# A change to a kernel

A Trainium2 kernel in raw Bass. Each change is traced through the code before it is run; then its result is given, and at the end why.

## The inputs

From the reference program:

~~~python
D_MODEL = 1024
BATCH = 1
SEQ = 512
DEPTH = 1
N_META = 16
D_MIX = D_MODEL
D_SC = D_MIX // 2
D_CF = D_MIX - D_SC
N_GROUPS_SC = 8
N_GROUPS_CF = 8
SC_WIDTH = 3
CF_WIDTH = 31
D_IN = 3 * D_SC + 2 * D_CF
PEER_HEADS = 8
PEER_N_KEYS = 128
PEER_N_EXPERTS = PEER_N_KEYS * PEER_N_KEYS
PEER_D_KEY = 256
PEER_D_HALF = PEER_D_KEY // 2
PEER_TOPK = 16
PEER_CHUNK = 256
EPS = 1e-6
FFN_HIDDEN = 2816
FFN_RESIDUAL_WEIGHT = 0.5
MLA_HEADS = 8
MLA_NOPE_DIM = 64
MLA_ROPE_DIM = 32
MLA_V_DIM = 64
Q_LORA_RANK = 192
KV_LORA_RANK = 128
ROPE_THETA = 10000.0
MAX_POS_OFFSET = 1024
FOX_HEADS = 8
FOX_HEAD_DIM = 64
FOX_WIDTH = FOX_HEADS * FOX_HEAD_DIM
FOX_BF_MIN = 1.0
FOX_BF_MAX = 6.0
MLA_WIDTH = MLA_HEADS * MLA_V_DIM
Q_BLOCK = 128
RMS_EPS = 1e-6
IN_SPLIT_SIZES = (Q_LORA_RANK, KV_LORA_RANK, MLA_ROPE_DIM,
                  FOX_WIDTH, FOX_WIDTH, FOX_WIDTH, FOX_HEADS,
                  D_MODEL, D_MODEL)
IN_WIDTH = sum(IN_SPLIT_SIZES)
_drawn_inputs = setup_inputs
def setup_inputs(seed=0):
    out = dict(first_inputs(seed))
    for name, value in second_inputs(seed + 1).items():
        if name != "x":
            out[name + "_2"] = value
    return out
def setup_inputs(seed=0):
    import zlib
    import numpy as np
    out = dict(_drawn_inputs(seed))
    spreads = {}
    factors = {'cf_ln_b': 2.936,
     'out_norm_g_sc': 3.05,
     'out_norm_g_cf': 2.974,
     'norm_ffn_g': 2.762,
     'ffn1_norm_2': 6.613,
     'mix_norm_2': 8.0,
     'mla_q_lat_norm_2': 8.0,
     'mla_kv_lat_norm_2': 8.0,
     'mla_q_nope_gain_2': 8.0,
     'mla_q_rope_gain_2': 8.0,
     'mla_k_nope_gain_2': 8.0,
     'mla_k_rope_gain_2': 8.0,
     'fox_q_gain_2': 8.0,
     'fox_k_gain_2': 8.0,
     'b_gate_2': 38.303,
     'ffn2_norm_2': 19.834}
    for name, (base, spread) in spreads.items():
        noise = np.random.default_rng([zlib.crc32(name.encode()), seed]).standard_normal(out[name].shape)
        drawn = base * np.exp(spread * noise) if base else spread * noise
        out[name] = __import__('jax').numpy.asarray(drawn.astype(out[name].dtype))
    for name, factor in factors.items():
        out[name] = (out[name] * factor).astype(out[name].dtype)
    return out
~~~

## The kernel

This version passes the check below. Parts that the changes do not touch are left out, as marked.

~~~python
from contextlib import ExitStack
import numpy as np
import concourse.bass as bass
from concourse import mybir
P = 128
F = mybir.dt.float32
U = mybir.dt.uint32
I32 = mybir.dt.int32
R = mybir.dt.float32r
BF = mybir.dt.bfloat16
ALU = mybir.AluOpType
ACT = mybir.ActivationFunctionType
X = mybir.AxisListType.X
EPS = 1e-6
D = 1024
NT = 4
# ... lines 17 to 53 left out
    return key[0] in SPLIT_NAMES or key[0] in SPLIT_LATE and key[2] == "B"
class Chunk:
    def __init__(self, i, key, n, s):
        self.i, self.key, self.n, self.slot, self.landed, self.s = i, key, n, i % 3, 16 * (i // 3 + 1), s
W = {}
SPLITS = []
for _i, (_key, _n) in enumerate(ORDER):
    W[_key] = Chunk(_i, _key, _n, len(SPLITS) if is_split(_key) else None)
# ... lines 62 to 64 left out
NPAIR = 7
PAIRS = 512
HALF = 256
# ... lines 68 to 78 left out
ON_PE = [i < HALF + 8 and not (i < 128 and i % 4 == 3) for i in range(PAIRS)]
# ... lines 80 to 84 left out
UP_TO = [(sum(ON_PE[:i]), i - sum(ON_PE[:i])) for i in range(PAIRS + 1)]
class Use:
    def __init__(self, bank, before, nth, after, when):
        self.bank, self.before, self.nth, self.after, self.when = bank, before, nth, after, when
# ... lines 89 to 91 left out
    def add(self, stage, banks, us=0.0, told=True):
# ... lines 93 to 98 left out
    def ring(self, stage, n, us=0.0):
# ... lines 100 to 106 left out
CALLS = [(0, 0, 1), (1, 0, 1)] + [(h, 0, NT) for h in range(2, 8)] + [(0, 1, NT), (1, 1, NT)]
# ... lines 108 to 111 left out
    for stage, n in (("norm0", 10), ("cf", 16), ("sc", 16), ("bg", 4)):
# ... lines 113 to 142 left out
        for stage, n, us in (("norm_m", 4, 1.5), ("lat", 2, 5.0), ("fq", 2, 7.0), ("ratem", x == "B", 0.0), ("fk", 2, 7.0),
                             ("cum", 1, 3.0), ("fv", 2, 7.0), ("tfq", 4, 1.0), ("tfk", 4, 2.0), ("tlat", 2, 1.0)):
# ... lines 145 to 157 left out
        for stage, n, us in (("br", 16, 1.8), ("wo", 4, 7.0)):
# ... lines 159 to 163 left out
    for key, _ in ORDER:
# ... lines 165 to 169 left out
        elif name in ("wq", "wr"):
            ends[key] = ("q", 2 * CALL_KEYS.index(key) + 1)
        elif name in ("f1", "f2"):
            ends[key] = ("up" + name[1] + p, c)
        elif name in ("d1", "d2") and c % 6 == 5:
# ... lines 175 to 179 left out
        elif name in ("qb", "kvb"):
# ... lines 181 to 206 left out
def program(nc, x, meta, wts, uv, rows, cols, pos, ident, tri, mask, out):
    with ExitStack() as ctx:
# ... lines 209 to 212 left out
        B = plan_banks().uses
# ... lines 214 to 216 left out
        resid = sb("resid", [P, NT, D])
# ... lines 218 to 220 left out
        idt = sb("idt", [P, P])
# ... lines 222 to 232 left out
        RAW = NA - 3 * 2048
        LOW = RAW - 2 * 4096
        def ar(name, off, n, dt=F):
            assert off + n <= NA
            return nc.alloc_sbuf_tensor_at(name, [P, n], dt, offset=base + 4 * off)[:]
# ... lines 238 to 240 left out
        def col(name, i, rows_=P):
            a, n = COLS[name]
            return colt[0:rows_, a + i:a + i + 1]
# ... lines 244 to 249 left out
        w_hi, w_lo, w_used = sem("weights_rounded"), sem("weights_split"), sem("weights_used")
# ... lines 251 to 253 left out
        v_step, s_step = sem("vector_step"), sem("scalar_step")
# ... lines 255 to 262 left out
        ft_hi, ft_lo, h_hi, h_lo = sem("rows_rounded"), sem("rows_split"), sem("hidden_rounded"), sem("hidden_split")
# ... lines 264 to 269 left out
        x2_done = sem("x2_done")
        fin_sq, fin_ms, fin_rs = sem("final_squared"), sem("final_mean"), sem("final_rate")
        added, silud = sem("row_added"), sem("hidden_silu")
# ... lines 273 to 281 left out
        sig_done = sem("gates_sigmoid")
# ... lines 283 to 303 left out
        MISC, CHAIN, PAIR = 2048, 3584, RAW - 2048 * NPAIR
        S = ar("scores", PAIR - 8192, 8192).rearrange("p (t g n) -> p t g n", t=4, g=16)
# ... lines 306 to 330 left out
        LAYER = CHAIN + 6144
# ... lines 332 to 357 left out
        SIGS = {x: [ar(f"sig{x}{i}", LAYER + a, 256 * n) for i, (a, n) in enumerate(places)]
                for x, places in (("A", ((12544, 2), (3072, 4), (6144, 10))), ("B", ((9728, 4), (3072, 2), (6144, 10))))}
        SIG = {x: [s[:, a:a + 256] for s in pieces for a in range(0, s.shape[1], 256)] for x, pieces in SIGS.items()}
        MT = ar("mt", LAYER, 2048).rearrange("p (k t) -> p k t", k=8)
        def parted(name, hi, lo, k):
            return [ar(f"{name}_{x}", a, k * HALF, R).rearrange("p (k t) -> p k t", k=k) for x, a in (("hi", hi), ("lo", lo))]
        FT2, H2 = parted("ft", LAYER, 0, 8), parted("hidden", LAYER + 2048, PAIR, 22)
        YFT2, YMT2 = parted("yft", LAYER + 10752, MISC + 512, 4), parted("ymt", LAYER + 2048, PAIR, 4)
# ... lines 366 to 372 stand in the diff
        assert LAYER + 14080 + HALF <= PAIR
        LF, LA, LB, CC = (small(32).rearrange("p (t h) -> p t h", t=4) for _ in range(4))
# ... lines 375 to 377 left out
        qs, qi_, qr_ = small(12), small(12), small(12)
# ... lines 379 to 385 left out
        def halves_of(s, k, kt, sl, n=2048):
            w = half(s)[:, :, 0:n].rearrange("p s (k n) -> p s k n", k=k)
            return w[:, 0, kt, sl], w[:, 1, kt, sl]
        NORMS = {0: 0, "hn": 5, "1A": 9, "mA": 11, "2A": 13, "1B": 15, "mB": 17, "2B": 19}
        FINAL = 21
        T0 = {"A": 0, "B": 2}
# ... lines 392 to 402 left out
        def taken(e, stage, n):
            b = B[stage, n]
            e.wait_ge(outs[b.bank], b.after)
        def row_used(e, i):
            if ON_PE[i]:
                e.wait_ge(v_used, UP_TO[i + 1][0])
            else:
                e.wait_ge(added, UP_TO[i + 1][1])
# ... lines 411 to 416 stand in the diff
            def chunk(c):
                if c.i >= 3:
                    was = W[ORDER[c.i - 3][0]]
                    if was.s is not None:
                        e.wait_ge(w_lo, 2 * was.s + 2)
                    else:
                        through(e, was.key)
# ... lines 424 to 426 left out
            e.dma_start(resid[:, 0, :], x[0:P, :]).then_inc(x_in[0], 16)
            e.dma_start(idt[:], ident[0]).then_inc(const_in, 16)
            e.dma_start(colt[:], cols).then_inc(const_in, 16)
            for t in range(1, NT):
                e.dma_start(resid[:, t, :], x[t * P:(t + 1) * P, :]).then_inc(x_in[t], 16)
# ... lines 432 to 452 left out
        def products(e):
            def mm(o, a, b, start, stop):
                return e.matmul(o, a, b, start=start, stop=stop)
            def mm3(o, a, b, start, stop):
                mm(o, a[0], b[0], start, False)
                mm(o, a[0], b[1], False, False)
                return mm(o, a[1], b[0], False, stop)
            def fresh(stage, n):
                b = B[stage, n]
                if b.before:
                    e.wait_ge(outs[b.bank], b.before)
                return bank[b.bank], full[b.bank]
            def turned_rows(k, stage, i, src, n=P):
                e.wait_ge(n_row, NORMS[k] + i + 1)
                for q in range(2):
                    o, done = fresh(stage, 2 * i + q)
                    for j in range(4):
                        kt = 4 * q + j
# ... lines 471 to 549 left out
            def scores_in_steps(c):
                h, a, b_ = CALLS[c]
# ... lines 552 to 603 left out
            def piece(key, k):
                c = W[key]
                if c.s is None:
                    e.wait_ge(w_in[c.slot], c.landed)
                    w = wbufs[c.slot][:, 0:c.n].rearrange("p (k n) -> p k n", k=k)
                    return lambda kt, sl: w[:, kt, sl]
                e.wait_ge(w_lo, 2 * c.s + 2)
                return lambda kt, sl: halves_of(c.s, k, kt, sl, c.n)
            def either(whole, halves, p):
                if p == "A":
                    return lambda kt, sl: whole[:, kt, sl]
# ... lines 615 to 621 stand in the diff
                order += [(m, i) for i in range(2) for m in range(cut, len(pieces))]
                for m, i in order:
                    key, nk = pieces[m]
                    w, kt0 = piece(key, nk), sum(n for _, n in pieces[:m])
                    if kt0 == 0:
                        fresh(stage, n0 + i)
                    for k_ in range(nk):
                        kt = kt0 + k_
                        if ready:
                            ready(i, kt)
                        ins = by(bank[use[i].bank][:, 0:width], lhs(kt, slice(i * P, (i + 1) * P)),
                                 w(k_, slice(0, width)), kt == 0, kt == total - 1)
                    if m == len(pieces) - 1:
# ... lines 635 to 661 stand in the diff
                for i in range(2):
                    ins = mm(o[:, i * P:(i + 1) * P], ones1[:], rate_on[i], True, True)
                ins.then_inc(done, 1)
# ... lines 665 to 699 stand in the diff
                    for j in range(4):
                        ins = e.transpose(o[0:n, j * P:(j + 1) * P], src[:, 4 * q + j, :], idt[:])
                    ins.then_inc(done, 1)
            def chain(p):
                t0, nth = T0[p], NTH[p]
# ... lines 705 to 715 stand in the diff
                rows_times("fk" + p, 0, [(("fqkv", 2, p), 4), (("fqkv", 3, p), 4)], ft)
                o, done = fresh("cum" + p, 0)
# ... lines 718 to 731 left out
                for i in range(2):
# ... lines 733 to 735 left out
                    e.transpose(o[:, 2 * P:3 * P], LAT[:, i, 192:320], idt[:]).then_inc(done, 1)
                attention(p, ft)
                for c in range(4):
# ... lines 739 to 743 left out
                    for j in range(4):
                        o, done = fresh("br" + p, 4 * c + j)
                        for kt in range(4):
                            ins = by(o[:, 0:HALF], w(kt, slice(j * P, (j + 1) * P)), yt(kt, slice(0, HALF)), kt == 0,
                                     kt == 3)
                        ins.then_inc(done, 1)
# ... lines 750 to 756 stand in the diff
                if n in (0, 11):
                    i = n // 11
                    sl, w = slice(i * P, (i + 1) * P), piece(("qb", 0, p), 2)
                    taken(e, "tlat" + p, i)
                    for h in range(2):
                        o, done = fresh(stage, PREP["q", i] + h)
                        mm(o[:, 0:384], QLT[:, 0, sl], w(0, slice(h * 384, (h + 1) * 384)), True, False)
                        mm(o[:, 0:384], QLT[0:64, 1, sl], w(1, slice(h * 384, (h + 1) * 384))[0:64], False, True).then_inc(done, 1)
                if n in (3, 14):
                    i = n // 14
                    sl, w = slice(i * P, (i + 1) * P), piece(("kvb", 0, p), 1)
                    for h in range(2):
                        o, done = fresh(stage, PREP["k", i] + h)
                        mm(o[:], KLT[:, sl], w(0, slice(h * 512, (h + 1) * 512)), True, True).then_inc(done, 1)
# ... lines 771 to 776 left out
            def attention(p, ft):
                t0, nth = T0[p], NTH[p]
                def gate(c, j):
# ... lines 780 to 844 left out
        def vector(e):
# ... lines 846 to 848 left out
            def tt(o, a, b, op):
                return e.tensor_tensor(o, a, b, op)
# ... lines 851 to 858 left out
            def turned_out(k, stage, i, gname, dst, tmps, n, off):
                ga = COLS[gname][0]
                for q in range(2):
# ... lines 862 to 864 left out
                    gv = colt[:, ga + 4 * q:ga + 4 * q + 4].unsqueeze(2).to_broadcast([P, 4, n])
# ... lines 866 to 868 left out
                for q in range(2):
                    tv = tmps[q].rearrange("p (j n) -> p j n", j=4)[:, :, 0:n]
                    e.wait_ge(n_hi, 2 * i + q + 1)
                    sl = (slice(None), slice(4 * q, 4 * q + 4), slice(off, off + n))
                    tt(dst[:, 1][sl], tv, dst[:, 0][sl].bitcast(F), ALU.subtract).then_inc(n_lo, 1)
            def split(s, steps=(0, 1)):
                if s is not None:
                    c = SPLITS[s]
                    for m in steps:
                        cut = slice(m * c.n // 2, (m + 1) * c.n // 2)
                        e.wait_ge(w_hi, 2 * s + m + 1)
                        tt(half(s)[:, 1, cut], wbufs[c.slot][:, cut], half(s)[:, 0, cut].bitcast(F),
                           ALU.subtract).then_inc(w_lo, 1)
            def norm(k, stage, gname, dst, tmps, sizes):
# ... lines 883 to 999 left out
            def normed_in(k, gname):
# ... lines 1001 to 1005 left out
                for n in range(4):
                    i, q = divmod(n, 2)
                    yield when(stage, n)
# ... lines 1009 to 1027 stand in the diff
                ts(hrs[:, 2 * (k[0] == "2"):2 * (k[0] == "2") + 2], nrs[:, c:c + 2], 0.5, None, ALU.mult).then_inc(rates_ok, 1)
            def four(a):
                return a.rearrange("p (j n) -> p j n", j=4)
            def hidden_rest(f, c):
                e.wait_ge(h_hi, 22 * (f - 1) + c + 1)
                tt(H2[1][:, c, :], fsg[c % 4], H2[0][:, c, :].bitcast(F), ALU.subtract).then_inc(h_lo, 1)
            def ffn(f, p):
# ... lines 1035 to 1038 left out
                for c in range(22):
# ... lines 1040 to 1042 left out
                    tt(H[:, c, :], fsg[c % 4], o[:, HALF:2 * HALF], ALU.mult).then_inc(out_, 1)
                    if f == 1:
                        positions(c)
                for h in range(2):
                    for i in range(2):
                        yield when(f"down{f}{p}", 2 * h + i)
# ... lines 1049 to 1054 stand in the diff
                    o, out_ = filled(e, up, c)
                    e.wait_ge(silud, 44 + 22 * (f - 1) + c + 1)
                    tt(fsg[c % 4], fsg[c % 4], o[:, HALF:2 * HALF], ALU.mult).then_inc(out_, 1)
                taken(e, f"rate{f}B", 0)
                for c in range(22):
                    o, _ = filled(e, up, c)
                    tt(fsg[c % 4], o[:, 0:HALF], RATE[str(f)], ALU.mult).then_inc(h_scaled, 1)
# ... lines 1062 to 1069 left out
                for q in range(5):
                    split(after((f"d{f}", q, "B")))
                for i in range(2):
# ... lines 1073 to 1078 stand in the diff
            def turned_angle(shift):
                ts(KI, ANG, 1.0 / TWO_PI, shift, ALU.mult, ALU.add).then_inc(v_step, vs_.up())
                mine()
                ts(KI, KI, MAGIC, None, ALU.add).then_inc(v_step, vs_.up())
                mine()
                ts(KI, KI, MAGIC, None, ALU.subtract).then_inc(v_step, vs_.up())
# ... lines 1085 to 1116 left out
            def head_means(parts, tmp, src):
                tt(tmp, src, src, ALU.mult).then_inc(v_step, vs_.up())
                mine()
                for a, b_ in parts:
                    ss, _, _ = place(heads[0] + parts.index((a, b_)))
                    e.tensor_reduce(ss, tmp[:, :, a:b_], X, ALU.add).then_inc(v_step, vs_.up())
                mine()
                for a, b_ in parts:
                    ss, q, _ = place(heads[0])
# ... lines 1126 to 1144 left out
            def rope(dst, src, k, tables, tmp):
                c1, s1, c2, s2 = (x.unsqueeze(1).to_broadcast([P, k, 16]) for x in tables)
                a, b_, c_, d_ = (tmp[:, i * k * 16:(i + 1) * k * 16].rearrange("p (h n) -> p h n", h=k)
# ... lines 1148 to 1188 left out
            def attention(p):
                t0, nth = T0[p], NTH[p]
                for n in range(38):
# ... lines 1192 to 1211 left out
                    if p == "B" and n >= 6 and (n - 6) % 8 == 7:
                        r = (n - 6) // 8
                        hi, lo = (x[:, :, r % 2 * P:(r % 2 + 1) * P] for x in (YFT2 if r < 2 else YMT2))
                        o, out_ = filled(e, "fin" + p, r)
                        e.wait_ge(yt_hi, r + 1)
                        tt(lo, four(o[:]), hi.bitcast(F), ALU.subtract).then_inc(out_, 1)
# ... lines 1218 to 1229 left out
            def chain(p):
                t0, nth = T0[p], NTH[p]
                two = slice(t0, t0 + 2)
                yield from ffn(1, p)
                if p == "A":
# ... lines 1235 to 1247 stand in the diff
                split(after(("lat", 0, p)))
                for i in range(2):
# ... lines 1250 to 1252 left out
                split(after(("lat", 1, p)))
# ... lines 1254 to 1258 left out
                for k, n in ((t0, 192), (4 + t0, 128), (8 + t0, 32)):
                    ts(qi_[:, k:k + 2], qs[:, k:k + 2], 1.0 / n, EPS, ALU.mult, ALU.add).then_inc(lat_ms, 1)
# ... lines 1261 to 1267 left out
                tt(LF[:, two], LF[:, two], LB[:, two], ALU.subtract).then_inc(c_made, 1)
# ... lines 1269 to 1309 left out
                for c in range(4):
                    for j in range(4):
# ... lines 1312 to 1315 left out
                        e.wait_ge(sig_done, 3 if p == "A" else 4 + 4 * c + j)
                        tt(sg, sg, o[:, 0:HALF], ALU.mult).then_inc(out_, 1)
                    split(after(("br", c, p)))
                    if c % 2:
                        for j in range(4):
# ... lines 1321 to 1323 left out
                            if p == "A":
                                tt(MT[:, n, :], SIG[p][n], SIG[p][8 + n], ALU.add).then_inc(m_add, 1)
                            else:
                                tt(SIG[p][n], SIG[p][n], SIG[p][8 + n], ALU.add).then_inc(mt_sum, 1)
                        for n in range(4 * (c // 2), 4 * (c // 2) + 4 if p == "B" else 0):
                            e.wait_ge(mt_hi, n + 1)
                            tt(MT2[1][:, n, :], SIG[p][n], MT2[0][:, n, :].bitcast(F), ALU.subtract).then_inc(m_add, 1)
                for h in range(2 if p == "A" else 1):
                    split(after(("wo", 2 * h, p)))
                    for i in range(2):
                        yield when("wo" + p, 2 * h + i)
# ... lines 1335 to 1347 stand in the diff
                    halved_rates("2B")
                    split(after(("wo", 3, p)), (1,))
                yield from ffn(2, p)
# ... lines 1351 to 1507 left out
        def scalar(e):
            ss = Count()
            def act(o, i, f, **kw):
                return e.activation(o, i, f, **kw)
# ... lines 1512 to 1525 left out
            def norm(k, stage, dst, tmps, rowbuf, sq, srcs, ready, mid):
# ... lines 1527 to 1607 left out
            act(warm, warm, ACT.Sqrt).then_inc(s_step, ss.up())
            taken(e, "var", 0)
            act(rstd, rstd, ACT.Sqrt).then_inc(rt_wide, 1)
            e.wait_ge(s_step, ss.n)
            act(warm, warm, ACT.Silu).then_inc(s_step, ss.up())
            for ct in range(4):
                e.wait_ge(nrm, ct + 1)
                act(accs[ct], accs[ct], ACT.Silu, scale=col("ln_g", ct), bias=col("ln_b", ct)).then_inc(silu_cf, 1)
# ... lines 1616 to 1619 left out
            def normed(k, p, ready):
                stage = "norm" + k if k[0] != "m" else "norm_" + k
                t0 = T0[p]
                for i in range(2):
                    yield when(stage, 0) - 9.0
                    ready(i)
                    squared(k, i, resid[:, t0 + i, :], frow[i])
                for i in range(2):
                    yield when(stage, 0) - 6.0
# ... lines 1629 to 1640 stand in the diff
                    e.wait_ge(n_rs, c + 1)
                    if k[0] != "m":
                        e.wait_ge(rates_ok, 1 + (k[0] == "2"))
                    act(rate_on[i], idt[:], ACT.Copy, scale=nrs[:, c:c + 1]).then_inc(rate_diag, 1)
            def rates_in(k):
                o, out_ = filled(e, "rate" + k + "B", 0)
                act(RATE[k], o[:, 0:HALF], ACT.Copy).then_inc(out_, 1)
            def hidden_first(f, c):
                taken(e, f"up{f}B", c)
                act(H2[0][:, c, :], fsg[c % 4], ACT.Copy).then_inc(h_hi, 1)
            def ffn(f, p, ready):
# ... lines 1652 to 1655 left out
                for c in range(22):
                    yield when(f"up{f}{p}", c)
                    if p == "A":
# ... lines 1659 to 1661 left out
                        act(fsg[c % 4], o[:, 0:HALF], ACT.Silu).then_inc(silud, 1)
# ... lines 1663 to 1671 left out
                        act(COS if c == 6 else SIN, RR, ACT.Sin).then_inc(sined, 1)
                if p == "B":
# ... lines 1674 to 1679 stand in the diff
                for i in range(2):
                    yield when(which + p, i)
                    o, out_ = filled(e, which + p, i)
                    act((FQ if which == "fq" else FK)[:, i, :, 0:64], o[:].rearrange("p (h n) -> p h n", h=8),
                        ACT.Copy, scale=rate_of(p, i)).then_inc(out_, 1)
            def heads_out(stage, n0, n, dst, i, gain):
                for q in range(2):
                    o, out_ = filled(e, stage, n0 + q)
                    act(dst[0:n, 4 * q:4 * q + 4, i * P:(i + 1) * P], o[0:n, :].rearrange("p (j t) -> p j t", j=4),
                        ACT.Copy, scale=col(gain, 0, n)).then_inc(out_, 1)
            def prepared(p, n):
                stage = "prep" + p
                if n in (1, 12):
                    i = n // 12
                    for h in range(2):
                        o, out_ = filled(e, stage, PREP["q", i] + h)
                        act(QM[0][:, 4 * h:4 * h + 4, :], o[:, 0:384].rearrange("p (h n) -> p h n", h=4),
                            ACT.Copy).then_inc(out_, 1)
                if n in (4, 15):
                    i = n // 15
                    e.wait_ge(kr_done, 2 * (NTH[p] + 1))
                    for h in range(2):
# ... lines 1702 to 1704 left out
                        act(d[:, :, 64:96], KR2[:, T0[p] + i, :].unsqueeze(1).to_broadcast([P, 4, 32]),
                            ACT.Copy).then_inc(s_step, ss.up())
                        act(VM[p][:, i, h * 256:(h + 1) * 256].rearrange("p (h n) -> p h n", h=4), src[:, :, 64:128],
                            ACT.Copy).then_inc(s_step, ss.up())
                        act(d[:, :, 0:64], src[:, :, 0:64], ACT.Copy).then_inc(out_, 1)
# ... lines 1710 to 1712 left out
                    heads_out(stage, PREP["tk", n // 22], 96, KMT[p], n // 22, "mk")
            def gate_in(p, c):
# ... lines 1715 to 1720 stand in the diff
                    yield when("look" + p, min(n, 31))
                    if n < 32:
# ... lines 1723 to 1732 left out
                    if p == "A" and 3 <= n < 35:
# ... lines 1734 to 1738 left out
                        act(PTB[p][r % 4][:, 0:w], o[:, 0:w], ACT.Copy).then_inc(out_, 1)
                    prepared(p, n)
                    if n == 2 and p == "A":
                        gate_in(p, 0)
# ... lines 1743 to 1748 stand in the diff
                        blk = (n - 6) // 8
                        i = blk % 2
                        o, out_ = filled(e, "fin" + p, blk)
                        src = o[:].rearrange("p (j t) -> p j t", j=4)
                        if p == "A":
                            act((YFT if blk < 2 else YMT)[:, :, i * P:(i + 1) * P], src, ACT.Copy).then_inc(out_, 1)
                        else:
                            act((YFT2 if blk < 2 else YMT2)[0][:, :, i * P:(i + 1) * P], src, ACT.Copy).then_inc(yt_hi, 1)
            def chain(p):
                t0, nth = T0[p], NTH[p]
                two = slice(t0, t0 + 2)
                def experts_done(i):
                    e.wait_ge(x2_done, t0 + i + 1)
# ... lines 1762 to 1764 left out
                def mixers_done(i):
                    taken(e, "wo" + p, i)
                    taken(e, "wo" + p, 2 + i)
                yield from ffn(1, p, experts_done)
                if p == "A":
                    yield from normed("m" + p, p, ffn_done)
                else:
# ... lines 1772 to 1782 stand in the diff
                    o, out_ = filled(e, "lat" + p, i)
                    if p == "B":
                        e.wait_ge(n_rs, NORMS["mB"] + i + 1)
                    act(LAT[:, i, :], o[:, 0:360], ACT.Copy, scale=rate_of(p, i)).then_inc(out_, 1)
                if p == "B":
                    rates_spread("mB")
                yield when("lat" + p, 1)
                rounded(after(("lat", 1, p)))
                def forgets():
# ... lines 1792 to 1794 left out
                    act(LB[:, two], LA[:, two], ACT.Exp, scale=-1.0).then_inc(s_step, ss.up())
                    e.wait_ge(s_step, ss.n)
                    act(LB[:, two], LB[:, two], ACT.Ln, bias=1.0).then_inc(lf_c, 1)
                if p == "A":
                    forgets()
                for i in range(2):
# ... lines 1801 to 1804 left out
                    act(TMP[:, 0:192], LAT[:, i, 0:192], ACT.Square, accum_out=qs[:, t:t + 1]).then_inc(s_step, ss.up())
# ... lines 1806 to 1821 left out
                for i in range(2):
                    yield when("fv" + p, i)
                    o, out_ = filled(e, "fv" + p, i)
                    act(VV[p][:, i, :], o[:], ACT.Copy, scale=rate_of(p, i)).then_inc(out_, 1)
# ... lines 1826 to 1831 left out
                for i in range(2):
                    yield when("tlat" + p, i)
                    o, out_ = filled(e, "tlat" + p, i)
                    sl = slice(i * P, (i + 1) * P)
                    act(QLT[:, 0, sl], o[:, 0:P], ACT.Copy, scale=col("g_ql", 0)).then_inc(s_step, ss.up())
                    act(QLT[0:64, 1, sl], o[0:64, P:2 * P], ACT.Copy, scale=col("g_ql", 1, 64)).then_inc(s_step, ss.up())
                    act(KLT[:, sl], o[:, 2 * P:3 * P], ACT.Copy, scale=col("g_kv", 0)).then_inc(out_, 1)
# ... lines 1839 to 1842 left out
                e.wait_ge(s_step, ss.n)
                if p == "A":
                    for c in range(8):
                        taken(e, "gate" + p, c)
# ... lines 1847 to 1857 stand in the diff
                        e.wait_ge(mt_sum, n + 1)
                        act(MT2[0][:, n, :], SIG[p][n], ACT.Copy).then_inc(mt_hi, 1)
# ... lines 1860 to 1872 stand in the diff
                if p == "A":
                    yield clock(505)
                    experts_done(2)
                    squared("1B", 0, resid[:, 2, :], frow[0])
                    yield clock(509)
                    turned_first("1B", 0, nearly)
            def scores_in_steps(c):
                h, a, b_ = CALLS[c]
                cut = slice(a * P, b_ * P)
                for s in range(2):
# ... lines 1883 to 1885 left out
                    act(QT[h % 2][:, s, cut], o[:, cut], ACT.Copy).then_inc(out_, 1)
                    yield
                for s in range(2):
                    o, out_ = filled(e, "S", 2 * c + s)
                    act(S[:, a:b_, 2 * h + s, :], o[:, cut].rearrange("p (t n) -> p t n", t=b_ - a),
                        ACT.Copy).then_inc(out_, 1)
# ... lines 1892 to 2068 left out
def arrange(i):
# ... lines 2070 to 2072 left out
    def put(name, k, block):
        kt = -(-block.shape[0] // P)
# ... lines 2075 to 2159 left out
~~~

## The check

Each version is built for the chip and then run in the instruction-level simulator with its race detector on. The run must end, and the outputs must be finite and agree with the reference within bounds. A version can fail by a data race, a semaphore race, a deadlock, NaN or inf, wrong values, a read of memory that it has not written, or a refusal by the build. The simulator fills memory that was never written with NaN and refuses most reads of bytes that still belong to an earlier tile.

## Change 1, to the kernel above

~~~diff
--- before.py
+++ after.py
@@ -366,7 +366,7 @@
         MT2 = parted("mt", LAYER, 0, 8)
         ntmp = [ar(f"ntmp{i}", PAIR + 512 * i, 512) for i in range(4)]
         assert MISC + 512 + 1024 <= CHAIN and PAIR + 6144 <= LOW
-        FTS = {"1": [FT2[0], ar("ft_early", LAYER + 10752, 8 * HALF, R).rearrange("p (k t) -> p k t", k=8)], "m": FT2, "2": FT2}
+        FTS = {"1": [FT2[0], ar("ft_early", LAYER + 10752, 8 * HALF, R).rearrange("p (k t) -> p k t", k=8)], "m": FT2, "2": parted("ft_late", CHAIN, CHAIN + 2048, 8)}
         nearly = [ar(f"nearly{i}", LAYER + 9728 + 512 * i, 512) for i in range(2)]
         rate_on = [rowt[:, P * i:P * i + P] for i in range(2)]
         RATE = {"1": rowt[:, HALF:2 * HALF], "2": rowt[:, HALF:2 * HALF], "m": ar("rate_m", LAYER + 14080, HALF)}
@@ -411,6 +411,8 @@
         def after(key):
             s = W[key].s
             return s + 2 if s is not None and EARLY <= s < len(SPLITS) - 2 else None
+        def rank(k, i, q):
+            return 4 * "1m2".index(k[0]) + (2 * i + q if k[0] == "1" else 2 * q + i)
         def when(stage, n):
             return B[stage, n].when
         def loads(e):
@@ -615,7 +617,7 @@
                 return lambda kt, sl: (halves[0][:, kt, sl], halves[1][:, kt, sl])
             def by(o, a, b, start, stop):
                 return mm3(o, a, b, start, stop) if isinstance(a, tuple) else mm(o, a, b, start, stop)
-            def rows_times(stage, n0, pieces, lhs, ready=None, width=512, by_tile=0):
+            def rows_times(stage, n0, pieces, lhs, ready=None, width=512, by_tile=0, between=()):
                 use = [B[stage, n0 + i] for i in range(2)]
                 total, cut = sum(nk for _, nk in pieces), len(pieces) - by_tile
                 order = [(m, i) for m in range(cut) for i in range(2)]
@@ -635,27 +637,45 @@
                         ins.then_inc(full[use[i].bank], 1)
                     elif i == 1:
                         ins.then_inc(w_used, 1)
+                    if (m, i) in between:
+                        between[m, i]()
             def normed(k):
                 for i in range(2):
                     turned_rows(k, "norm" + k if k[0] != "m" else "norm_" + k, i, frow[i])
                 for n in range(4):
                     taken(e, "norm" + k if k[0] != "m" else "norm_" + k, n)
-            def turned_unscaled(k, from_):
-                stage = "norm" + k if k[0] != "m" else "norm_" + k
-                for i in range(2):
-                    if from_ is not None:
-                        taken(e, from_, i)
-                        taken(e, from_, 2 + i)
-                    elif i == 0:
-                        e.wait_ge(x2_done, T0["B"] + 1)
-                    else:
-                        e.wait_ge(added, UP_TO[PAIRS][1])
-                    for q in range(2):
-                        o, done = fresh(stage, 2 * i + q)
-                        for j in range(4):
-                            kt = 4 * q + j
-                            ins = e.transpose(o[:, j * P:(j + 1) * P], resid[:, T0["B"] + i, kt * P:(kt + 1) * P], idt[:])
-                        ins.then_inc(done, 1)
+            def turned_unscaled(k, i, q):
+                if k == "2B":
+                    taken(e, "woB", 2 * q + i)
+                elif k == "mB":
+                    taken(e, "down1B", 2 * q + i)
+                elif i == 0:
+                    e.wait_ge(x2_done, T0["B"] + 1)
+                else:
+                    e.wait_ge(added, UP_TO[PAIRS][1])
+                o, done = fresh("norm" + k if k[0] != "m" else "norm_" + k, 2 * i + q)
+                for j in range(4):
+                    kt = 4 * q + j
+                    ins = e.transpose(o[:, j * P:(j + 1) * P], resid[:, T0["B"] + i, kt * P:(kt + 1) * P], idt[:])
+                ins.then_inc(done, 1)
+            def first_columns(k):
+                for i in range(2):
+                    turned_unscaled(k, i, 0)
+            def first_piece(f, ft):
+                key = (f"f{f}", 0, "B")
+                s = W[key].s
+                o, done = fresh(f"up{f}B", 0)
+                for g in range(2):
+                    for kt in range(8):
+                        if g == 0 and kt % 4 == 0:
+                            if f == 2 and kt:
+                                turned_unscaled("2B", 1, 1)
+                            e.wait_ge(w_lo, 2 * s + kt // 4 + 1)
+                            e.wait_ge(ft_lo, 3 + kt // 4 if f == 1 else 10 + kt // 2)
+                        ins = mm3(o[:, g * HALF:(g + 1) * HALF], halves_of(s, 8, kt, slice(g * P, (g + 1) * P)),
+                                  ft(kt, slice(0, HALF)), kt == 0, kt == 7)
+                ins.then_inc(done, 1)
+                rates_out(str(f))
             def rates_out(k):
                 o, done = fresh("rate" + k + "B", 0)
                 e.wait_ge(rate_diag, 2 * "1m2".index(k) + 2)
@@ -665,35 +685,31 @@
             def ffn(f, p):
                 if p == "A":
                     normed(f"{f}{p}")
-                else:
-                    turned_unscaled(f"{f}{p}", None if f == 1 else "wo" + p)
-                    e.wait_ge(ft_lo, 4 if f == 1 else 12)
+                elif f == 1:
+                    for i in range(2):
+                        for q in range(2):
+                            turned_unscaled("1B", i, q)
                 ft, hidden = either(FT, FTS[str(f)], p), either(H, H2, p)
                 def made(kt):
                     if p == "A":
                         taken(e, f"up{f}{p}", kt)
                     else:
                         e.wait_ge(h_lo, 22 * (f - 1) + kt + 1)
-                for c in range(22):
-                    s = W[f"f{f}", c, p].s
-                    if c or p == "A":
-                        w = piece((f"f{f}", c, p), 8)
-                    else:
-                        e.wait_ge(w_lo, 2 * s + 1)
-                        w = lambda kt, sl, s=s: halves_of(s, 8, kt, sl)
+                if p == "B":
+                    first_piece(f, ft)
+                for c in range(p == "B", 22):
+                    w = piece((f"f{f}", c, p), 8)
                     o, done = fresh(f"up{f}{p}", c)
                     for g in range(2):
                         for kt in range(8):
-                            if c == g == 0 and kt == 4 and p == "B":
-                                e.wait_ge(w_lo, 2 * s + 2)
                             ins = by(o[:, g * HALF:(g + 1) * HALF], w(kt, slice(g * P, (g + 1) * P)),
                                      ft(kt, slice(0, HALF)), kt == 0, kt == 7)
                     ins.then_inc(done, 1)
-                    if c == 0 and p == "B":
-                        rates_out(str(f))
                 for h in range(2):
                     rows_times(f"down{f}{p}", 2 * h, [((f"d{f}", h * 6 + q, p), 4 if q < 5 else 2) for q in range(6)], hidden,
-                               None if h else lambda i, kt: made(kt), by_tile=2 if h and p == "B" else 0)
+                               None if h else lambda i, kt: made(kt), by_tile=2 if h and p == "B" else 0,
+                               between={(0, 1): lambda: first_columns("mB"), (4, 1): lambda: turned_unscaled("mB", 0, 1)}
+                               if h and p == "B" and f == 1 else ())
             def heads_turned(stage, n0, n, src):
                 for q in range(2):
                     o, done = fresh(stage, n0 + q)
@@ -705,11 +721,10 @@
                 ffn(1, p)
                 if p == "A":
                     normed("m" + p)
-                else:
-                    turned_unscaled("m" + p, "down1" + p)
                 ft, yf, ym, mt = either(FT, FT2, p), either(YFT, YFT2, p), either(YMT, YMT2, p), either(MT, MT2, p)
                 rows_times("lat" + p, 0, [(("lat", 0, p), 4), (("lat", 1, p), 4)], ft,
-                           None if p == "A" else lambda i, kt: e.wait_ge(ft_lo, 6 + 2 * i), 360, 0 if p == "A" else 2)
+                           None if p == "A" else lambda i, kt: e.wait_ge(ft_lo, 6 if kt < 4 else 7 + i), 360,
+                           between={(0, 0): lambda: turned_unscaled("mB", 1, 1)} if p == "B" else ())
                 rows_times("fq" + p, 0, [(("fqkv", 0, p), 4), (("fqkv", 1, p), 4)], ft)
                 if p == "B":
                     rates_out("m")
@@ -750,7 +765,9 @@
                 for h in range(2):
                     rows_times("wo" + p, 2 * h, [(("wo", 2 * h, p), 4), (("wo", 2 * h + 1, p), 4)], mt,
                                None if h else lambda i, kt: e.wait_ge(m_add, 8 * nth + kt + 1),
-                               by_tile=2 if h and p == "B" else 0)
+                               by_tile=2 if h and p == "B" else 0,
+                               between={(0, 0): lambda: first_columns("2B"), (0, 1): lambda: turned_unscaled("2B", 0, 1)}
+                               if h and p == "B" else ())
                 ffn(2, p)
             def prepared(p, n):
                 nth, stage = NTH[p], "prep" + p
@@ -1009,19 +1026,18 @@
                     o, out_ = filled(e, stage, n)
                     gv = colt[:, ga + 4 * q:ga + 4 * q + 4].unsqueeze(2).to_broadcast([P, 4, P])
                     tt(FT[:, 4 * q:4 * q + 4, i * P:(i + 1) * P], four(o[:]), gv, ALU.mult).then_inc(out_, 1)
-            def turned_gained(k, i, gname, tmps):
+            def turned_gained(k, i, gname, tmps, qs=(0, 1)):
                 stage, ga = "norm" + k if k[0] != "m" else "norm_" + k, COLS[gname][0]
-                for n in (2 * i, 2 * i + 1):
-                    q = n % 2
+                for q in qs:
+                    n = 2 * i + q
                     o, out_ = filled(e, stage, n)
                     gv = colt[:, ga + 4 * q:ga + 4 * q + 4].unsqueeze(2).to_broadcast([P, 4, P])
-                    tt(four(tmps[n % len(tmps)]), four(o[:]), gv, ALU.mult).then_inc(out_, 1)
-            def turned_rest(k, i, tmps):
-                for n in (2 * i, 2 * i + 1):
-                    q = n % 2
+                    tt(four(tmps[rank(k, i, q) % len(tmps)]), four(o[:]), gv, ALU.mult).then_inc(out_, 1)
+            def turned_rest(k, i, tmps, qs=(0, 1)):
+                for q in qs:
                     hi, lo = (x[:, 4 * q:4 * q + 4, i * P:(i + 1) * P] for x in FTS[k[0]])
-                    e.wait_ge(ft_hi, 4 * "1m2".index(k[0]) + n + 1)
-                    tt(lo, four(tmps[n % len(tmps)]), hi.bitcast(F), ALU.subtract).then_inc(ft_lo, 1)
+                    e.wait_ge(ft_hi, rank(k, i, q) + 1)
+                    tt(lo, four(tmps[rank(k, i, q) % len(tmps)]), hi.bitcast(F), ALU.subtract).then_inc(ft_lo, 1)
             def halved_rates(k):
                 c = NORMS[k]
                 e.wait_ge(n_rs, c + 2)
@@ -1049,6 +1065,11 @@
                         add_tile(f"down{f}{p}", 2 * h + i, i, h, 0.5)
             def come_down(f, h, i):
                 add_tile(f"down{f}B", 2 * h + i, T0["B"] + i, h, hrs[:, 2 * (f - 1) + i:2 * (f - 1) + i + 1])
+            def first_columns(k, gname, tmps):
+                for i in range(2):
+                    turned_gained(k, i, gname, tmps, (0,))
+                for i in range(2):
+                    turned_rest(k, i, tmps, (0,))
             def second_ffn(f):
                 up = f"up{f}B"
                 def multiplied(c):
@@ -1073,6 +1094,8 @@
                     come_down(f, 0, i)
                 for q in range(5, 10):
                     split(after((f"d{f}", q, "B")))
+                    if q == 6 and f == 1:
+                        first_columns("mB", "g_m2", nearly)
                 if f == 2:
                     for i in range(2):
                         come_down(f, 1, i)
@@ -1235,13 +1258,14 @@
                     yield from normed_in("m" + p, "g_m2")
                 else:
                     come_down(1, 1, 0)
-                    split(after(("d1", 10, p)))
+                    split(after(("d1", 10, p)), (0,))
+                    turned_gained("mB", 0, "g_m2", nearly, (1,))
+                    split(after(("d1", 10, p)), (1,))
                     come_down(1, 1, 1)
-                    turned_gained("mB", 0, "g_m2", ntmp)
-                    turned_rest("mB", 0, ntmp)
+                    turned_rest("mB", 0, nearly, (1,))
                     split(after(("d1", 11, p)))
-                    turned_gained("mB", 1, "g_m2", ntmp)
-                    turned_rest("mB", 1, ntmp)
+                    turned_gained("mB", 1, "g_m2", nearly, (1,))
+                    turned_rest("mB", 1, nearly, (1,))
                     for i in range(2):
                         mean_of("mB", i)
                 yield when("lat" + p, 1)
@@ -1335,13 +1359,15 @@
                         add_tile("wo" + p, 2 * h + i, t0 + i, h)
                     split(after(("wo", 2 * h + 1, p)))
                 if p == "B":
+                    first_columns("2B", "g_f2", ntmp)
                     add_tile("wo" + p, 2, t0, 1)
+                    turned_gained("2B", 0, "g_f2", ntmp, (1,))
                     split(after(("wo", 2, p)), (0,))
+                    turned_rest("2B", 0, ntmp, (1,))
                     add_tile("wo" + p, 3, t0 + 1, 1)
-                    for i in range(2):
-                        turned_gained("2B", i, "g_f2", ntmp)
-                        turned_rest("2B", i, ntmp)
                     split(after(("wo", 2, p)), (1,))
+                    turned_gained("2B", 1, "g_f2", ntmp, (1,))
+                    turned_rest("2B", 1, ntmp, (1,))
                     for i in range(2):
                         mean_of("2B", i)
                     split(after(("wo", 3, p)), (0,))
@@ -1629,12 +1655,12 @@
                     c = NORMS[k] + i
                     e.wait_ge(n_rs, c + 1)
                     act(frow[i], resid[:, t0 + i, :], ACT.Copy, scale=nrs[:, c:c + 1]).then_inc(n_row, 1)
-            def turned_first(k, i, tmps):
-                for n in (2 * i, 2 * i + 1):
-                    q = n % 2
+            def turned_first(k, i, tmps, qs=(0, 1)):
+                for q in qs:
+                    n = 2 * i + q
                     taken(e, "norm" + k if k[0] != "m" else "norm_" + k, n)
                     act(FTS[k[0]][0][:, 4 * q:4 * q + 4, i * P:(i + 1) * P],
-                        tmps[n % len(tmps)].rearrange("p (j n) -> p j n", j=4), ACT.Copy).then_inc(ft_hi, 1)
+                        tmps[rank(k, i, q) % len(tmps)].rearrange("p (j n) -> p j n", j=4), ACT.Copy).then_inc(ft_hi, 1)
             def rates_spread(k):
                 for i in range(2):
                     c = NORMS[k] + i
@@ -1674,6 +1700,9 @@
                     hidden_first(f, 21)
                 for q in range(10):
                     rounded(after((f"d{f}", q, p)))
+                    if q == 6 and f == 1 and p == "B":
+                        for i in range(2):
+                            turned_first("mB", i, nearly, (0,))
             def rate_of(p, i):
                 return nrs[:, NORMS["mB"] + i:NORMS["mB"] + i + 1] if p == "B" else 1.0
             def heads_in(which, p):
@@ -1715,6 +1744,13 @@
                 o, out_ = filled(e, "gate" + p, c)
                 act(SIG[p][2 * c], o[:, 0:HALF], ACT.Identity, bias=col("bg", 2 * c)).then_inc(s_step, ss.up())
                 act(SIG[p][2 * c + 1], o[:, HALF:2 * HALF], ACT.Identity, bias=col("bg", 2 * c + 1)).then_inc(out_, 1)
+            def second_sigmoids(a, b_):
+                e.wait_ge(s_step, ss.n)
+                for x in range(a, b_):
+                    c, j = divmod(x, 4)
+                    n = 8 - 8 * (c % 2) + 4 * (c // 2) + j
+                    taken(e, "gateB", n // 2)
+                    act(SIG["B"][n], SIG["B"][n], ACT.Sigmoid, bias=col("bg", n)).then_inc(sig_done, 1)
             def attention(p):
                 t0, nth = T0[p], NTH[p]
                 for n in range(38):
@@ -1743,6 +1779,8 @@
                     for c, at in GATE_AT[p].items():
                         if n == at[1] + 1 and p == "A":
                             gate_in(p, c)
+                    if p == "B" and n in (33, 34, 35):
+                        second_sigmoids(4 * (n - 33), min(4 * (n - 32), 10))
                     if n in SPLIT_AT:
                         rounded(after((*SPLIT_AT[n], p)))
                     if n >= 6 and (n - 6) % 8 == 7:
@@ -1772,11 +1810,11 @@
                     ffn_done(0)
                     squared("mB", 0, resid[:, t0, :], frow[0])
                     rounded(after(("d1", 10, p)))
+                    turned_first("mB", 0, nearly, (1,))
                     rounded(after(("d1", 11, p)))
-                    for i in range(2):
-                        turned_first("mB", i, ntmp)
                     ffn_done(1)
                     squared("mB", 1, resid[:, t0 + 1, :], frow[1])
+                    turned_first("mB", 1, nearly, (1,))
                 rounded(after(("lat", 0, p)))
                 for i in range(2):
                     yield when("lat" + p, i)
@@ -1847,11 +1885,7 @@
                     for piece in SIGS[p]:
                         act(piece, piece, ACT.Sigmoid).then_inc(sig_done, 1)
                 else:
-                    for c in range(4):
-                        for j in range(4):
-                            n = 8 - 8 * (c % 2) + 4 * (c // 2) + j
-                            taken(e, "gate" + p, n // 2)
-                            act(SIG[p][n], SIG[p][n], ACT.Sigmoid, bias=col("bg", n)).then_inc(sig_done, 1)
+                    second_sigmoids(10, 16)
                 for c in range(4):
                     rounded(after(("br", c, p)))
                     for n in range(4 * (c // 2), 4 * (c // 2) + 4 if p == "B" and c % 2 else 0):
@@ -1860,13 +1894,15 @@
                 for q in range(2):
                     rounded(after(("wo", q, p)))
                 if p == "B":
+                    for i in range(2):
+                        turned_first("2B", i, ntmp, (0,))
                     mixers_done(0)
                     squared("2B", 0, resid[:, t0, :], frow[0])
                     rounded(after(("wo", 2, p)))
-                    for i in range(2):
-                        turned_first("2B", i, ntmp)
+                    turned_first("2B", 0, ntmp, (1,))
                     mixers_done(1)
                     squared("2B", 1, resid[:, t0 + 1, :], frow[1])
+                    turned_first("2B", 1, ntmp, (1,))
                     rounded(after(("wo", 3, p)))
                     rates_spread("2B")
                 yield from ffn(2, p, mixers_done)
~~~

### Trace

1. Hunks, in order.
- `FTS["2"]` moves from `FT2` (LAYER, 0) to `ft_late` (CHAIN, CHAIN+2048).
- `rank` numbers the quarter transposes.
- `rows_times` gains `between`.
- `turned_unscaled` handles one quarter. `first_columns` and `first_piece` are new on the tensor engine.
- `ffn`, `lat` and `wo` issue the transposes inside matmul streams, and `lat` loses `by_tile=2`.
- Vector `turned_gained/turned_rest` and scalar `turned_first` take `qs`, with `nearly` replacing `ntmp` for mB.
- Ten of the sixteen B sigmoids move into attention steps 33..35.

2. Numbering. For "1", rank is 2i+q: (0,0)=0, (0,1)=1, (1,0)=2, (1,1)=3, as before. For "m" it is 4+2q+i: (0,0)=4, (1,0)=5, (0,1)=6, (1,1)=7. For "2" it is 8..11 in the same pattern. Scalar issue for mB is (0,0),(1,0) at q==6, then (0,1), then (1,1). Vector rests follow the same order, so `ft_hi >= rank+1` and the `ft_lo` values name exactly the intended quarter.

3. Readers of FT.
- `first_piece` with f=1 waits ft_lo 3 at kt 0, which covers (0,0) and (1,0), then 4 at kt 4.
- With f=2 it waits 10, then 10+4//2=12. Both column halves are covered for both tiles.
- `lat` waits 6 for kt<4, then 7+i: 7 is (0,1) and 8 is (1,1). After lat all eight are in, so `fq` needs no wait.
- The removed waits of 4 and 12 are replaced by kt 4 of g=0, before g=1.

4. Residual halves. A q=0 transpose reads columns 0:512 and waits `taken(down1B, i)` or `taken(woB, i)`. A q=1 transpose waits index 2+i. The adds are `add_tile(..., 2*h+i, ..., h)`, so h is the column half and each wait fits. The add of h=1 touches other columns.

5. Does mB deadlock in down1B h=1? With cut=4 the order is (0,0),(0,1),...,(3,1),(4,0),(5,0),(4,1),(5,1).
- After (0,1) the tensor engine has used chunk d1 6 and issued w_used, then waits for down1B 0 and 1. Vector `come_down(1,0,i)` precedes the q=5..9 loop.
- Assuming consecutive splits, vector at q==6 has just split d1 8. Scalar rounds d1 8, then runs `turned_first`. The tensor engine needs only d1 6 to reach the transposes.
- After (4,1), quarter (0,1) waits down1B 2, whose full came at (5,0). Vector does `come_down(1,1,0)`, half of lat 0's split, then the gain.
- That split needs d1 10 released, which happens at (4,1), before `between` runs. No cycle.
- Quarter (1,1) sits after lat (0,0), which waits only for lat 0's split and ft_lo 6. Vector does `come_down(1,1,1)` and the lat 1 split before gaining it. This closes too.

6. 2B in wo. By_tile=2 with two pieces gives (0,0),(1,0),(0,1),(1,1).
- `first_columns` after (0,0) waits woB 0 and 1, which vector added in its h=0 loop; vector also split wo 3 there.
- After (0,1), quarter (0,1) waits woB 2, full at (1,0).
- wo 2 is released at (0,1), so f2 0 can be rounded, which vector's `split(..., (0,))` needs.
- Quarter (1,1) is issued in `first_piece` at kt 4, before the waits for w_lo second half and ft_lo 12. It waits woB 3. Vector adds woB 3 after rest(0,1), and ft_lo 10 was already given by `first_columns`. No cycle.

7. PSUM. The planner is unchanged while issue order changes: norm 2 precedes norm 1, norms 0 and 2 precede wo 3, and up2B 0 precedes norm 3. This breaks only if such neighbours share a bank within about three ring steps. The ring's size is left out; its in-flight distances stay short of a full ring if it has the usual eight banks. An open accumulation in one bank is untouched by a transpose into another: the Trainium skill's PSUM page limits the bit clearing to the written bank and quadrants. Up2B 0's interrupted group is in its own bank.

8. Scratch for mB. `nearly` has two entries: ranks 4,5,6,7 go to 0,1,0,1. Entry 0 is rewritten by gain (0,1) only after vector's rests of (0,0) and (1,0), each of which waited for scalar's read through ft_hi. The old `ntmp` lies at PAIR, which is H2's low half and still read by down1B; `nearly` is LAYER+9728..10752, past H2's high half, which ends at LAYER+7680, and before `ft_early`. Separate bytes among the printed buffers.

9. FT writes for mB. The high part is LAYER..LAYER+2048. Its last reader is up1B, earlier in matmul order than the transposes whose full count gates vector and then scalar. The low part is 0..2048, and no printed buffer there is live then.

10. FT for 2B. MT2 occupies LAYER and 0 and is still read by wo, so reusing FT2 would race. `ft_late` is CHAIN..CHAIN+4096, and 4096 < 6144 keeps it below LAYER; YFT2's low part ends at MISC+512+1024 = 3584 = CHAIN exactly. Other tenants of CHAIN are left out; those of attention would be dead, ordered by the norm full counts behind the attention and br matmuls. `ntmp` at PAIR overlaps YMT2's low part, whose br matmuls are complete before the transposes' full. H2's later writes follow the rests.

11. Same-engine read-after-write. `turned_rest` reads a tile vector itself wrote, but through ft_hi, which scalar raises only after `taken` of that gain. That is a semaphore path, as the skill's DRAIN warning requires.

12. Sigmoids. Steps 33, 34, 35 take x 0..3, 4..7, 8..9; the tail takes 10..15: all sixteen in the old order, so `sig_done` 4+4c+j still matches. Each waits `taken(gateB, n//2)`: gates 4,5, then 0,1, then 6. Could gate 6 be drained too late? `GATE_AT` for B is left out, and nothing printed shows such a cycle. SIG B pieces (LAYER+3072, +6144, +9728) miss YMT2 high (+2048..3072) and YFT2 high (+10752).

13. Python details. `range(p == "B", 22)` gives 1..21. `(m, i) in ()` is false. `rates_out` still follows up 0, and the half-chunk waits 2s+1 and 2s+2 are kept. Lat's w_used still comes once, now after (0,1) in the new order.

14. Weighing. All printed counts and orders close. The riskiest new access is `ft_late` at CHAIN during wo, supported by attention being over through the norm banks' full counts. Unseen tenants and `GATE_AT` leave some doubt. The forecast is that it passes.

Verdict before the run: it passes the check (chance of passing: 82 in 100).

### Result

The version passed the check. It also gave the right result on a Trainium2 chip.

## Why change 1 passed

A near version failed with a data race:

~~~text
RaceCondition: Single-core race (core 0)
WRITE(ft_hi_159) without proper synchronization with prior op READ(mt_hi_167) which is PE instruction #5963, but this WRITE is only synchronized with PE instructions through #5950.
Prior Instruction I-8045 :  PE Matmult wait:S[bank3_out]>=72 out=[dt.float32@bank3_set:[[512, 128], [1, 512]]] in=[dt.float32r@half0_52_set:[[4096, 128], [1, 512]], dt.float32r@mt_hi_167_set+128:[[2048, 128], [1, 128]]] start_tensor_calc=True stop_tensor_calc=False tile_size=(128, 128) tile_position=(0, 0) 
[cut]
~~~

From that version to this one:

~~~diff
--- before.py
+++ after.py
@@ -367,5 +367,5 @@
         ntmp = [ar(f"ntmp{i}", PAIR + 512 * i, 512) for i in range(4)]
         assert MISC + 512 + 1024 <= CHAIN and PAIR + 6144 <= LOW
-        FTS = {"1": [FT2[0], ar("ft_early", LAYER + 10752, 8 * HALF, R).rearrange("p (k t) -> p k t", k=8)], "m": FT2, "2": FT2}
+        FTS = {"1": [FT2[0], ar("ft_early", LAYER + 10752, 8 * HALF, R).rearrange("p (k t) -> p k t", k=8)], "m": FT2, "2": parted("ft_late", CHAIN, CHAIN + 2048, 8)}
         nearly = [ar(f"nearly{i}", LAYER + 9728 + 512 * i, 512) for i in range(2)]
         rate_on = [rowt[:, P * i:P * i + P] for i in range(2)]
@@ -669,7 +669,7 @@
                     for kt in range(8):
                         if g == 0 and kt % 4 == 0:
-                            e.wait_ge(w_lo, 2 * s + kt // 4 + 1)
                             if f == 2 and kt:
                                 turned_unscaled("2B", 1, 1)
+                            e.wait_ge(w_lo, 2 * s + kt // 4 + 1)
                             e.wait_ge(ft_lo, 3 + kt // 4 if f == 1 else 10 + kt // 2)
                         ins = mm3(o[:, g * HALF:(g + 1) * HALF], halves_of(s, 8, kt, slice(g * P, (g + 1) * P)),
@@ -1366,7 +1366,7 @@
                     turned_rest("2B", 0, ntmp, (1,))
                     add_tile("wo" + p, 3, t0 + 1, 1)
+                    split(after(("wo", 2, p)), (1,))
                     turned_gained("2B", 1, "g_f2", ntmp, (1,))
                     turned_rest("2B", 1, ntmp, (1,))
-                    split(after(("wo", 2, p)), (1,))
                     for i in range(2):
                         mean_of("2B", i)
~~~

The riskiest place is the early split of the rows for the last feed-forward block. `first_columns("2B")` now runs after piece (0, 0) of the second `wo` half, so scalar can write the high part of the split while later `wo` matmuls still read `MT2`. `MT2` sits at LAYER and 0. `FTS["2"]` as `FT2` used the same two places. This version puts it at `parted("ft_late", CHAIN, CHAIN + 2048, 8)`, which ends at CHAIN+4096, below LAYER = CHAIN+6144. `YFT2`'s low part ends at 2048+512+1024 = 3584 = CHAIN.

The near version's message names that overlap. It reports WRITE(ft_hi_159) against READ(mt_hi_167), PE instruction #5963, while the write is synchronized only through #5950. The matmul reads `mt_hi_167_set+128`, the second tile's columns, likely piece (0, 1), issued after those transposes. The rule comes from the message: the write needs an order after every reader, and the transposes' counts give none over later matmuls.

The near version also waited for the second half of the first `f2` chunk before the last 2B transposes, while vector split that half only after gaining them. That is likely a deadlock if the splits are consecutive. Its message does not show it. Here `turned_unscaled("2B", 1, 1)` precedes the wait, and vector's split precedes the gain.

The trace in hindsight. The forecast was right. Step 10 decided it: it saw that `FT2` would race with `MT2`, and it placed `ft_late`. Step 6 covers the wait cycle.

Step 5 is false in one phrase: lat (0,0) "waits only for lat 0's split and ft_lo 6". It also calls `fresh`, which waits on the bank when `b.before` is set. Step 8 is false where it says that `nearly` has "separate bytes among the printed buffers": the first piece of `SIGS["B"]`, at LAYER+9728 with 4 * 256 elements, covers exactly LAYER+9728..10752. Those two are kept apart by time, not by place: the gates of B are written in its attention, after the mB splits.

Step 7 rested on a guess about the ring size. Steps 5 and 6 assumed consecutive splits, step 10 left out other tenants of CHAIN, and step 12 left out B's `GATE_AT`. The pass settles that none of these broke the simulated run, and the chip run gave the right result.

To carry over. When work is moved ahead of the end of a matmul stream, check that its destination does not alias an operand that the rest of the stream still reads, and that no wait before it depends on something that the engine it feeds does only after using it.
